# A change to a kernel

A Trainium2 kernel in raw Bass. Each change is traced through the code before it is run; then its result is given, and at the end why.

## The inputs

From the reference program:

~~~python
D_MODEL = 1024
BATCH = 1
SEQ = 512
DEPTH = 2
DEC_BATCH = 8
DEC_SEQ = 1
PAST_LEN = 4096
PAGE_SIZE = 128
N_META = 16
N_MIXERS = 2
N_RET_LAYERS = (DEPTH + 1) // 2
N_CONV_LAYERS = DEPTH // 2
RET_HEADS = 4
RET_DK = D_MODEL // RET_HEADS
RET_DV = 2 * RET_DK
RET_VDIM = RET_HEADS * RET_DV
RET_IN = 2 * D_MODEL + 2 * RET_VDIM
RET_CHUNK = 128
ROPE_BASE = 10000.0
CONV_DIM = D_MODEL
CONV_WIDTH = 3
D_FF = 2816
FFN_CONV_WIDTH = 3
NORM_EPS = 1e-6
GN_EPS = 1e-6
kernel_name = "retnet_shortconv_convffn_decoder_step"
_drawn_inputs = setup_inputs
def setup_inputs(seed: int = 0) -> dict:
    key = jax.random.key(seed)
    ks = jax.random.split(key, 20)
    nrm = jax.random.normal
    f32 = jnp.float32
    return {
        "x_prompt": nrm(ks[0], (BATCH, SEQ, D_MODEL), f32),
        "x_sample": nrm(ks[1], (DEC_BATCH, DEC_SEQ, D_MODEL), f32),
        "state_ret": 0.05 * nrm(ks[2], (N_RET_LAYERS, DEC_BATCH, RET_HEADS, RET_DK, RET_DV), f32),
        "state_conv": nrm(ks[3], (N_CONV_LAYERS, DEC_BATCH, CONV_WIDTH - 1, CONV_DIM), f32),
        "state_ffn": nrm(ks[4], (DEPTH, DEC_BATCH, FFN_CONV_WIDTH - 1, D_FF), f32),
        "meta_tokens": nrm(ks[5], (N_META, D_MODEL), f32),
        "norm_mix": 1.0 + 0.05 * nrm(ks[6], (DEPTH, D_MODEL), f32),
        "norm_ffn": 1.0 + 0.05 * nrm(ks[7], (DEPTH, D_MODEL), f32),
        "norm_final": 1.0 + 0.05 * nrm(ks[8], (D_MODEL,), f32),
        "w_ret_in": nrm(ks[9], (N_RET_LAYERS, D_MODEL, RET_IN), f32) * D_MODEL ** -0.5,
        "w_ret_out": nrm(ks[10], (N_RET_LAYERS, RET_VDIM, D_MODEL), f32) * RET_VDIM ** -0.5,
        "w_sc_in": nrm(ks[11], (N_CONV_LAYERS, D_MODEL, 3 * CONV_DIM), f32) * D_MODEL ** -0.5,
        "w_sc_conv": nrm(ks[12], (N_CONV_LAYERS, CONV_WIDTH, CONV_DIM), f32) * CONV_WIDTH ** -0.5,
        "w_sc_out": nrm(ks[13], (N_CONV_LAYERS, CONV_DIM, D_MODEL), f32) * CONV_DIM ** -0.5,
        "w_ffn_in": nrm(ks[14], (DEPTH, D_MODEL, 2 * D_FF), f32) * D_MODEL ** -0.5,
        "w_ffn_conv": nrm(ks[15], (DEPTH, FFN_CONV_WIDTH, D_FF), f32) * FFN_CONV_WIDTH ** -0.5,
        "b_ffn_conv": 0.02 * nrm(ks[16], (DEPTH, D_FF), f32),
        "w_ffn_out": nrm(ks[17], (DEPTH, D_FF, D_MODEL), f32) * D_FF ** -0.5,
    }
def setup_inputs(seed=0):
    import zlib
    import numpy as np
    out = dict(_drawn_inputs(seed))
    spreads = {}
    factors = {'b_ffn_conv': 3.849}
    for name, (base, spread) in spreads.items():
        noise = np.random.default_rng([zlib.crc32(name.encode()), seed]).standard_normal(out[name].shape)
        drawn = base * np.exp(spread * noise) if base else spread * noise
        out[name] = __import__('jax').numpy.asarray(drawn.astype(out[name].dtype))
    for name, factor in factors.items():
        out[name] = (out[name] * factor).astype(out[name].dtype)
    return out
~~~

## The kernel

This version passes the check below. Parts that the changes do not touch are left out, as marked.

~~~python
from contextlib import ExitStack
import numpy as np
import concourse.bass as bass
from concourse import mybir
F32 = mybir.dt.float32
F32R = mybir.dt.float32r
ACT = mybir.ActivationFunctionType
ALU = mybir.AluOpType
P = 128
D = 1024
KD = D // P
N_META, SEQ, NB = 16, 512, 8
TP = N_META + SEQ
T = TP + NB
HEADS, DK, DV = 4, 256, 512
VDIM = HEADS * DV
DFF = 2816
JF = DFF // P
# ... lines 19 to 24 left out
DEC_Q, DEC_ROW = N_LATE, 2 * N_LATE
DEC_STATE, DEC_TAIL, DEC_MASK = DEC_ROW + 5, DEC_ROW + 6, DEC_ROW + 30
DEC_STACK, DEC_ALL = DEC_MASK + 1, DEC_MASK + 25
TILE = 32
C_RET = 8
N_RET = T - C_RET
X_HALVES = ((0, C_RET + N_RET // 2), (C_RET + N_RET // 2, N_RET // 2))
N_SC = T - 12
UNIT = 1024
NR, NS = 2, 4
U_HEAD = 16
U_FFN_IN = [HEADS * U_HEAD, HEADS * U_HEAD + 44 + 22 + 24 + 8]
U_FFN_OUT = [u + 44 for u in U_FFN_IN]
U_SC_IN = U_FFN_OUT[0] + 22
# ... lines 39 to 45 stand in the diff
DOWN = PAIR_A + PAIR_B
XW_RET = X_SETUP + 8 * HEADS
XW_FFN = [XW_RET + 8, XW_RET + 24]
XW_SC = XW_RET + 16
N_CONST = 9
STACK_ZERO = N_CONST + 2
QL_ZERO = N_CONST + 3
ONES_SET = N_CONST + 5
Z_AT = (2, 4, 7, 8)
SEED = 3
FIN_A = (0, 256)
FIN_B = (256, 520)
FIN_SQ = (0, 1, 3, 4)
FIN_STAT = (6, 1, 7)
# ... lines 60 to 62 left out
def build(nc, io):
    ctx = ExitStack()
    def sem(name):
        return ctx.enter_context(nc.semaphore(name))
    def sb(name, shape, dt=F32, scope=ctx):
        return scope.enter_context(nc.sbuf_tensor(name, shape, dt))
    with ctx:
        X = sb("x_res", [P, KD, T])
        with ExitStack() as s0:
            YT = sb("y_t", [P, KD, 520], scope=s0)
# ... lines 73 to 80 left out
        CF = sb("ffn_consts", [P, JF, FF_ROWS])
# ... lines 82 to 95 left out
        with ExitStack() as s1:
            SQ = sb("x_squares", [P, KD, T], scope=s1)
        with ExitStack() as s2:
            with ExitStack() as s3:
                VH = sb("v_rows_hi", [P, 4, DV], F32R, scope=s3)
                VL = sb("v_rows_lo", [P, 4, DV], F32R, scope=s3)
            ZRH = sb("ret_z_hi", [P, 4, N_RET], F32R, scope=s2)
            ZRL = sb("ret_z_lo", [P, 4, N_RET], F32R, scope=s2)
            S = sb("states", [P, NB, 2 * DV], scope=s2)
            O = sb("q_k_or_out", [P, 4, T], scope=s2)
            Q, K = O[:, 0:2, :], O[:, 2:4, :]
            with ExitStack() as s6:
                V = sb("v_rows", [P, 5, DV], scope=s6)
                PR = sb("scores", [P, PCOL[4]], scope=s6)
                VS = sb("v_tail_stack", [P, DV], F32R, scope=s6)
            VB = sb("v_bcast", [P, NB, DV], scope=s2)
            KT = sb("k_tail_stack", [P, DK], F32R, scope=s2)
            with ExitStack() as s7:
                KNH = sb("k_rows_hi", [P, 4, DK], F32R, scope=s7)
                KNL = sb("k_rows_lo", [P, 4, DK], F32R, scope=s7)
            G = sb("gate", [P, 4 * N_RET], scope=s2)
            SE = sb("scores_end", [P, 24], scope=s2)
            SS = sb("scores_end_stack", [P, 24], F32R, scope=s2)
            SH = sb("sample_rows_hi", [P, DV], F32R, scope=s2)
            QG = sb("dec_q", [P, 2, NB], scope=s2)
            ONE_OF = sb("sample_ones", [P, 2, TILE], scope=s2)
            KD8 = sb("dec_k", [P, 2, NB], scope=s2)
            DEC = sb("decay", [P, DEC_ALL], scope=s2)
            QL = sb("late_q_decayed", [P, 2, N_LATE + NB], scope=s2)
            COS = sb("cos_r", [P, T], scope=s2)
# ... lines 126 to 134 stand in the diff
        const_in, ffn_in, tab_in = sem("const_in"), sem("ffn_in"), sem("tab_in")
        x_in = [sem(f"x_in{k}") for k in range(KD)]
        raw_in = [sem(f"raw_in{r}") for r in range(NR)]
        dec_in = sem("dec_in")
        s_in = [sem(f"s_in{b}") for b in range(NB)]
        s_out = [sem(f"s_out{b}") for b in range(NB)]
        v_sent, kv_sent, copied, sent = (
            sem("v_sent"), sem("kv_sent"), sem("copied"), sem("sent"))
        vb_in = [sem(f"vb_in{half}") for half in range(2)]
        head_stored, rows_seen = sem("head_stored"), sem("rows_seen")
        const_ready = sem("const_ready")
        unit_done = sem("unit_done")
        mix_in = sem("mix_in")
        part_in = [sem(f"first_part_in{n}") for n in range(2)]
# ... lines 149 to 174 left out
        g_rs, g_lin, z_mul, z_lo = sem("g_rs"), sem("g_lin"), sem("z_mul"), sem("ret_z_lo_ready")
# ... lines 176 to 178 left out
        ys_out, ys_sent = sem("ys_out"), sem("ys_sent")
# ... lines 180 to 199 left out
        w_all = io["w_units"]
        block = ctx.enter_context(nc.Block())
        @block.gpsimd
        def _(pool):
# ... lines 204 to 208 left out
            pool.memset(HL[:, KD * T:].bitcast(F32), 0.0).then_inc(const_ready, 1)
            pool.memset(HT[:], 0.0).then_inc(const_ready, 1)
            pool.memset(TMP[:, 3, 0:NB], 0.0).then_inc(const_ready, 1)
            pool.wait_ge(const_ready, 1)
            pool.affine_select(out=IDENT[:], in_=IDENT[:], compare_op=ALU.not_equal, fill=1.0, base=0,
                               pattern=[[-1, P]], channel_multiplier=1).then_inc(const_ready, 1)
            pool.memset(SEEDT[:, 0:1], 0.0).then_inc(unit_done, NS)
            pool.memset(SEEDT[:, 1:2], 0.0).then_inc(hi_ready, NR)
            pool.memset(SEEDT[:, 2:3], 0.0).then_inc(lo_ready, NR)
            pool.memset(SEEDT[:, 3:4], 0.0).then_inc(up_read, SEED)
            pool.memset(SEEDT[:, 4:5], 0.0).then_inc(sc_read, SEED)
            pool.memset(ONE_OF[:], 0.0).then_inc(const_ready, 1)
            pool.memset(KT[:].bitcast(F32), 0.0).then_inc(const_ready, 1)
            pool.memset(QL[:, :, N_LATE:], 0.0).then_inc(const_ready, 1)
# ... lines 223 to 230 stand in the diff
                need = m * i + (c + 1)
                sp.wait_ge(hi_ready, need)
                sp.wait_ge(lo_ready, need)
                if c == U_SC_IN + 4:
                    sp.sem_inc(head_stored, 1)
                src = w_all[bass.ds(m * i + c, 1)].rearrange("o p n -> (o p) n")
                sp.dma_start(RAW[:, c % NR, :], src).then_inc(raw_in[c % NR], 16)
            def in_heads(h, n):
                if 6 <= n <= 9:
                    sp.wait_ge(tail_read, 4 * h + (n - 5))
                load(n, U_HEAD, h)
            def x_tile(k):
                sp.dma_start(X[:, k, :], io["x_all"][:, k, :]).then_inc(x_in[k], 16)
            st_in = io["state_ret"][0].rearrange("b h (i e) v -> b h i (e v)", e=2)
            st_out = io["ret_s"][0].rearrange("b h (i e) v -> b h i (e v)", e=2)
            kv_dst = io["ret_p"][0, 0].rearrange("h (i e) v -> h i (e v)", e=2)
# ... lines 247 to 252 left out
            in_heads(0, 1)
            for k in range(4, KD):
                x_tile(k)
            in_heads(0, 2)
            sp.dma_start(COS[:], io["cos"]).then_inc(tab_in, 16)
            sp.dma_start(SIN[:], io["sin"]).then_inc(tab_in, 16)
            in_heads(0, 3)
            sp.dma_start(CD[:], io["model_consts"]).then_inc(const_in, 16)
            sp.dma_start(CF[:], io["ffn_consts"]).then_inc(ffn_in, 16)
            def ffn_in_unit(l, i, n):
                load(U_FFN_IN[l] + 4 * i + n)
            def next_unit(h, n):
                if h < HEADS - 1:
                    in_heads(h + 1, n)
                else:
                    ffn_in_unit(0, 0, n)
            def store_state(h, b):
                sp.wait_ge(s_upd, NB * h + (b + 1))
                sp.dma_start(st_out[b, h], S[:, b, :]).then_inc(s_out[b], 16)
            def head(h, first, last):
                def load_state(b):
# ... lines 274 to 290 stand in the diff
                sp.wait_ge(v_tail, 4 * h + 4)
                sp.dma_start(VSCR, V[16:24, 4, :]).then_inc(v_sent, 16)
                for n in range(11, 14):
# ... lines 294 to 316 stand in the diff
            for l in range(2):
# ... lines 318 to 329 stand in the diff
                    load(U_FFN_OUT[l] + n)
                    if n == 4:
                        sp.wait_ge(gf_kept, JF * (l + 1))
                        sp.dma_start(io["ffn_last"][l], GF[l][:].rearrange("p t j -> p (t j)")).then_inc(sent, 16)
            ffn_units(0)
            with sp.Fori(0, 4) as i:
                for n in range(6):
                    load(U_SC_IN + n, 6, i)
            for n in range(8):
                load(U_SC_OUT + n)
            sp.wait_ge(gc_kept, KD)
            sp.dma_start(io["conv_last"], GC[:].rearrange("p t j -> p (t j)")).then_inc(sent, 16)
            ffn_units(1)
            for b in range(4):
                sp.wait_ge(rows_dve, FIN_ROWS[b])
                sp.wait_ge(rows_act, FIN_ROWS[b])
                sp.dma_start(io["y_prompt"][0, P * b:P * (b + 1), :], YN[:, b, :]).then_inc(sent, 16)
            sp.wait_ge(copied, 48)
            sp.wait_ge(sent, 16 * (4 + 2 + 1))
            sp.wait_ge(ys_sent, 16)
        @block.tensor
        def _(pe):
            mm = pe.matmul
            def three(s, w, lhs, xh, xl, first, last):
                wh, wl = lhs
                for n, (a, b) in enumerate(((wh, xh), (wh, xl), (wl, xh))):
                    lo = 0
                    for half, at, n_col in spans(w):
                        out = mm(PS[:, 2 * s + half, at:at + n_col], a, b[:, lo:lo + n_col],
                                 start=first and n == 0, stop=last and n == 2)
# ... lines 360 to 425 left out
            def head(h, first, last):
# ... lines 427 to 440 left out
                def samples(b0):
# ... lines 442 to 448 left out
                for n in range(4, 8):
                    if n > 5:
                        samples(4 * (n - 6))
# ... lines 452 to 571 left out
                for p, kks in ((0, (0, 1)), (1, (0, 1)), (0, (2, 3)), (1, (2, 3)), (2, (0, 1, 2, 3)), (3, (0, 1, 2, 3))):
# ... lines 573 to 579 left out
                    for kk in kks:
                        if p == 0:
                            pe.wait_ge(z_lo, 4 * h + (kk + 1))
# ... lines 583 to 586 left out
            for h in range(HEADS):
                head(h, h == 0, h == HEADS - 1)
            def ffn(l, norm):
# ... lines 590 to 593 left out
                def body(i, first):
                    if first:
                        pe.wait_ge(x_written, x_all - 2)
                        pair_of_k(c0, PAIR_A, u0, w, h_ready=8 * norm, between=lambda: norm_statistic(norm, x_all, n_in))
                        pe.wait_ge(rstd, norm + 1)
                    else:
                        pe.wait_ge(up_read, 2 * i + (JF * l + SEED))
                        pair_of_k(c0, PAIR_A, u0, w, 4, i)
                        pe.wait_ge(gate_read, 2 * i + JF * l)
                    pair_of_k(c0 + 4, PAIR_B, u0 + 2, wo, 4, i)
                body(0, True)
                with pe.Fori(1, JF // 2) as i:
                    body(i, False)
                parts = ((0, 256, 256), (1, 0, 264)) if l == 1 else spans(wo)
                def down(t, c, j, kk, only=None):
                    at = kk * 512 + t * P
                    wh, wl = WH[:, c % NS, at:at + P], WL[:, c % NS, at:at + P]
                    for q, (a, z) in enumerate(((wh, ZH), (wh, ZL), (wl, ZH))):
                        lo = 0
                        for half, to, n_col in parts:
                            if only in (None, half):
                                out = mm(PS[:, 2 * DOWN[t] + half, to:to + n_col], a, z[:, j, lo:lo + n_col],
                                         start=j == 0 and q == 0, stop=j == JF - 1 and q == 2)
                            lo += n_col
                    return out
                for n in range(22 if l == 0 else 20):
# ... lines 620 to 625 left out
                    for kk, t in order:
                        j = 2 * v + kk
                        if g == 0 and t == 0:
                            pe.wait_ge(ff_lo, JF * l + 8 * l + j + 1)
                        if j == 0:
                            if g == 1:
                                pe.wait_ge(x_written, XW_FFN[l] - 8 + t + 1)
                            elif t == 0:
                                pe.wait_ge(up_read, JF * (l + 1) + SEED)
                            elif t >= 2:
                                pe.wait_ge(gate_read, JF * (l + 1) + t - 3)
# ... lines 637 to 642 left out
            def final(down):
# ... lines 644 to 652 left out
                def row_squares(tile, half, first=False, last=False):
                    for b in (2 * half, 2 * half + 1):
                        out = mm(PS[:, FIN_STAT[half], 300 + b:301 + b], TMP[:, tile, b * P:b * P + P], MEAN_D[:, 0:1],
                                 start=first and b == 2 * half, stop=last and b == 2 * half + 1)
                    return out
                def sample_squares(tile, first=False, last=False):
                    return mm(PS[:, FIN_STAT[2], 308:316], MEAN_D[:], TMP[:, tile, SEQ:SEQ + NB], start=first, stop=last)
# ... lines 660 to 665 left out
                for t in finish(1):
                    if t == 0:
# ... lines 668 to 671 left out
                        row_squares(FIN_SQ[3], 0, last=True).then_inc(fin_stat, 1)
# ... lines 673 to 687 left out
                row_squares(FIN_SQ[3], 1, last=True).then_inc(fin_stat, 1)
# ... lines 689 to 698 left out
                sample_squares(FIN_SQ[3], last=True).then_inc(fin_stat, 1)
            ffn(0, 1)
            w = N_SC // 2
            def sc_body(i, first):
                for pair in range(2):
                    for which in range(3):
                        slots = PAIRS[(pair + which) % 2]
                        n = pair * 6 + which * 2
                        if first and n == 0:
                            pe.wait_ge(x_written, XW_FFN[0] - 2)
                            pair_of_k(12, slots, U_SC_IN, w, h_ready=16,
                                      between=lambda: norm_statistic(2, XW_FFN[0], N_SC))
# ... lines 711 to 716 left out
            with pe.Fori(1, 2) as i:
                sc_body(i, False)
            for n in range(8):
# ... lines 720 to 728 left out
                for kk in range(4):
                    k = 4 * half + kk
                    if pair == 0:
                        pe.wait_ge(ff_lo, JF + k + 1)
                    for e in range(2):
                        out = three(slots[e], w, lhs_pair(c, kk, e), ZH[:, k, :], ZL[:, k, :], k == 0, k == KD - 1)
# ... lines 735 to 737 left out
        def _(act):
            fn = act.activation
            act.dma_start(MIX[:], io["mix_gain"].rearrange("p k o -> p (k o)")).then_inc(mix_in, 16)
            def split_hi(c, m=0, i=0):
                act.wait_ge(unit_done, m * i + (c + 1))
                rounds = c // NR + 1
                act.wait_ge(raw_in[c % NR], (16 * m // NR) * i + 16 * rounds)
                fn(WH[:, c % NS, :], RAW[:, c % NR, :], ACT.Copy).then_inc(hi_ready, 1)
# ... lines 746 to 777 left out
            split_hi(1)
# ... lines 779 to 785 left out
            split_hi(2)
            square_x(3)
            square_x(4)
            split_hi(3)
            for k in range(5, KD):
                square_x(k)
            split_hi(NS)
            fn(SEEDT[:, 6:7], EPST[:], ACT.Sqrt).then_inc(warm, 1)
            split_hi(NS + 1)
# ... lines 795 to 798 left out
            def outer(h, b):
                if b == 0:
                    act.wait_ge(z_mul, 8 * h + 8)
                if b in (0, NB // 2):
                    act.wait_ge(vb_in[b // (NB // 2)], 16 * h + 16)
                if b >= 2:
                    act.wait_ge(s_upd, 8 * h + (b - 1))
                for e in range(2):
                    at = (b % 2) * 1024 + e * DV
                    fn(G[:, at:at + DV], VB[:, b, :], ACT.Copy, scale=KD8[:, e, b:b + 1]).then_inc(samp_kv, 1)
            def head(h, first, last):
# ... lines 810 to 816 left out
                if first:
                    split_hi(2 + NS, U_HEAD, h)
                    fold(0)
                else:
                    split_hi(NS, U_HEAD, h)
                    split_hi(1 + NS, U_HEAD, h)
                    fold(0)
                    split_hi(2 + NS, U_HEAD, h)
                split_hi(3 + NS, U_HEAD, h)
                fold(4)
                split_hi(4 + NS, U_HEAD, h)
# ... lines 828 to 841 left out
                    act.wait_ge(prep_step, 12)
                act.wait_ge(knat_done, 2 * h + 1)
                for j in range(4):
                    src = PS[:, (6, 6, 7, 7)[j], (j % 2) * DK:(j % 2 + 1) * DK]
                    fn(KNH[:, j, :], src, ACT.Copy, scale=DEC[:, DEC_ROW + j:DEC_ROW + j + 1]).then_inc(kn_ready, 1)
                act.wait_ge(knat_done, 2 * h + 2)
                act.wait_ge(const_ready, STACK_ZERO)
                for at in (0, 64):
                    fn(KT[at:at + 16, :], PS[0:16, 3, 0:DK], ACT.Copy, scale=DEC[0:16, DEC_ROW + 4:DEC_ROW + 5]).then_inc(kt_hi, 1)
                act.wait_ge(v_tail, 4 * h + 4)
                act.wait_ge(vs_base, h + 1)
                for at in (0, 32):
                    fn(VS[at:at + 24, :], V[0:24, 4, :], ACT.Copy).then_inc(vs_hi, 1)
                act.wait_ge(p_ready, 5 * h + 5)
# ... lines 856 to 865 stand in the diff
                    act.wait_ge(inner_done, 4 * h + (dt + 1))
                    at = 1024 * INNER[dt] + CUT + C_RET
                    fn(O[:, dt, C_RET:], PS[:].rearrange("p b n -> p (b n)")[:, at:at + N_RET], ACT.Copy).then_inc(o_ready, 1)
                split_hi(8 + NS, U_HEAD, h)
                act.wait_ge(kv_sent, 16 * h + 16)
                for dt in range(4):
                    act.wait_ge(o_cent, 4 * h + (dt + 1))
                    fn(TMP[:, dt, 0:N_RET], O[:, dt, C_RET:], ACT.Square).then_inc(o_sq, 1)
                split_hi(9 + NS, U_HEAD, h)
                act.wait_ge(gstat_done, 2 * h + 2)
                root(3, N_RET // 2, halves(TMP[:, 4, 0:N_RET]), g_std)
                def silu(t):
                    act.wait_ge(g_lin, 4 * h + (t + 1))
                    g = G[:, t * N_RET:(t + 1) * N_RET]
                    fn(g, g, ACT.Silu).then_inc(g_silu, 1)
                def z_round(dt):
                    act.wait_ge(z_mul, 8 * h + Z_AT[dt])
                    fn(ZRH[:, dt, :], O[:, dt, C_RET:], ACT.Copy).then_inc(z_hi, 1)
                silu(0)
                silu(1)
                z_round(0)
                z_round(1)
                silu(2)
                silu(3)
                z_round(2)
                z_round(3)
                split_hi(10 + NS, U_HEAD, h)
                split_hi(11 + NS, U_HEAD, h)
# ... lines 894 to 901 stand in the diff
                            norm_tile(k, 1, C_RET, N_RET, D_FFN)
                if last:
                    split_hi(15 + NS, U_HEAD, h)
            for h in range(HEADS):
                head(h, h == 0, h == HEADS - 1)
# ... lines 907 to 920 stand in the diff
                        j = 2 * i + t
                        fn(TMP[:, 2 + t, 0:n_out - NB], TMP[:, t, 2:n_out - 6], ACT.Identity,
                           bias=CF[:, bass.ds(j, 1), FF_BIAS + l], scale=CF[:, bass.ds(j, 1), FF_CONV + 3 * l]).then_inc(conv_some, 1)
                        fn(TMP[:, 2 + t, n_out - NB:n_out], CF[:, bass.ds(j, 1), 16 * l:16 * l + NB].rearrange("p o b -> p (o b)"),
                           ACT.Copy).then_inc(conv_some, 1)
                    split_hi(u0 + 2 + NS, 4, i)
                    for t in range(2):
# ... lines 928 to 942 stand in the diff
                    if m % 11 == 10 and (g is not None or m == 10):
                        for k in range(4 * (m // 11), 4 * (m // 11) + 4):
                            act.wait_ge(x_written, XW_FFN[l] - 8 + k + 1)
                            norm_tile(k, norm_no, c, n, g)
                    c_u = U_FFN_OUT[l] + m + NS
                    if c_u < U_ALL:
                        split_hi(c_u)
            ffn(0, 1)
            down_norm(0, 2, 12, N_SC, D_MIX + 1)
            def sc_body(i, first):
                for pair in range(2):
                    for n in range(4):
                        split_hi(U_SC_IN + NS + 6 * pair + n, 12, i)
                        if first and pair == 0 and n == 0:
                            act.wait_ge(stat_done, 3)
                            root(3, N_SC // 2, halves(R[:, 12:]), rstd)
                    for t in range(2):
                        j = 4 * i + 2 * pair + t
                        act.wait_ge(sc_read, 12 * i + (SEED + 6 * pair + 3 + t))
                        fn(TMP[:, 2 + t, 2:N_SC - NB], TMP[:, t, 0:N_SC - NB - 2], ACT.Copy,
                           scale=CD[:, bass.ds(j, 1), D_CONV]).then_inc(conv_some, 1)
                        fn(TMP[:, 2 + t, N_SC - NB:N_SC], CD[:, bass.ds(j, 1), D_STATE:D_STATE + NB].rearrange("p o b -> p (o b)"),
                           ACT.Copy).then_inc(conv_some, 1)
                    for n in range(4, 6):
                        split_hi(U_SC_IN + NS + 6 * pair + n, 12, i)
                    for t in range(2):
                        act.wait_ge(sc_read, 12 * i + (SEED + 6 * pair + 5 + t))
                        fn(ZH[:, bass.ds(4 * i + 2 * pair + t, 1), :].rearrange("p o n -> p (o n)"), TMP[:, 2 + t, 0:N_SC],
                           ACT.Copy).then_inc(ff_hi, 1)
            sc_body(0, True)
            with act.Fori(1, 2) as i:
                sc_body(i, False)
            for n in range(8):
                split_hi(U_SC_OUT + NS + n)
# ... lines 977 to 1002 left out
            act.wait_ge(fin_rn, 1)
            act.wait_ge(fin_t, 2)
            fin_rows(0, 1, 2)
            for t in range(2, 4):
                fin_square(1, t)
                fin_scale(1, t)
            act.wait_ge(fin_t, 4)
            fin_rows(1, 1, 6)
            act.wait_ge(fin_stat, 2)
            fn(RN[:, 2:4], PS[:, FIN_STAT[1], 302:304], ACT.Sqrt, bias=EPST[:]).then_inc(fin_root, 1)
            act.wait_ge(fin_rn, 2)
            act.wait_ge(fin_t, 6)
            fin_rows(2, 1, 3)
            act.wait_ge(fin_t, 8)
# ... lines 1017 to 1022 stand in the diff
            def split_lo(c, m=0, i=0):
                dve.wait_ge(hi_ready, m * i + (NR + c + 1))
                tt(WL[:, c % NS, :], RAW[:, c % NR, :], WH[:, c % NS, :].bitcast(F32), ALU.subtract).then_inc(lo_ready, 1)
            def norm_tile(k, norm, c, n, g):
                if g is not None:
                    dve.wait_ge(h_hi, 8 * norm + k)
                    stt(h_cols(HL, k, c, n), X[:, k, c:c + n], CD[:, k, g:g + 1], h_cols(HH, k, c, n).bitcast(F32),
                        ALU.mult, ALU.subtract).then_inc(h_lo, 1)
                dve.wait_ge(h_sq, 8 * norm + k + 1)
                if k == 1:
                    tt(TMP[:, 2, 0:n], TMP[:, 0, 0:n], TMP[:, 1, 0:n], ALU.add).then_inc(ss_sum, 1)
                elif k > 1:
                    dve.wait_ge(ss_sum, 7 * norm + k - 1)
                    tt(TMP[:, 2, 0:n], TMP[:, 2, 0:n], TMP[:, k % 2, 0:n], ALU.add).then_inc(ss_sum, 1)
# ... lines 1037 to 1081 left out
            def prepare(dst, s0, s1, w0, w1, bias, n):
# ... lines 1083 to 1085 left out
                c = G[:, JF * NB:(JF + n) * NB].rearrange("p (j b) -> p j b", b=NB)
# ... lines 1087 to 1095 left out
            def prepare_all():
                dve.wait_ge(ffn_in, 16)
                for l in range(2):
                    st = CF[:, :, 16 * l:16 * l + 16].rearrange("p j (b r) -> p j r b", r=2)
                    w0 = FF_CONV + 3 * l
                    prepare(CF[:, :, 16 * l:16 * l + NB], st[:, :, 0, :], st[:, :, 1, :], CF[:, :, w0:w0 + 1],
                            CF[:, :, w0 + 1:w0 + 2], CF[:, :, FF_BIAS + l:FF_BIAS + l + 1], JF)
# ... lines 1103 to 1116 left out
            def update(h, b):
                dve.wait_ge(samp_kv, 16 * h + (2 * b + 2))
                at = (b % 2) * 1024
                stt(S[:, b, :], S[:, b, :], DEC[:, DEC_STATE:DEC_STATE + 1], G[:, at:at + 1024], ALU.mult, ALU.add).then_inc(s_upd, 1)
            def head(h, first, last):
# ... lines 1122 to 1241 left out
                def z_rest(dt):
                    dve.wait_ge(z_hi, 4 * h + (dt + 1))
                    tt(ZRL[:, dt, :], O[:, dt, C_RET:], ZRH[:, dt, :].bitcast(F32), ALU.subtract).then_inc(z_lo, 1)
# ... lines 1245 to 1262 left out
                gate_linear(3)
                z_product(2)
                z_product(3)
                z_rest(2)
                z_rest(3)
                split_lo(NS + 10, U_HEAD, h)
                split_lo(NS + 11, U_HEAD, h)
                for p in range(4):
                    dve.wait_ge(unit_done, U_HEAD * h + (NS + 13 + p))
                    for e in range(2):
                        x = halves(X[:, 2 * p + e, C_RET:])
                        tt(x, x, slot(PAIRS[p % 2][e], N_RET // 2), ALU.add).then_inc(x_written, 1)
                    if not (last and p == 3):
                        split_lo(NS + 12 + p, U_HEAD, h)
# ... lines 1277 to 1284 stand in the diff
                head(h, h == 0, h == HEADS - 1)
# ... lines 1286 to 1304 stand in the diff
                    split_lo(u0 + 1 + NS, 4, i)
                    for t in range(2):
                        j = 2 * i + t
                        dve.wait_ge(up_read, 2 * i + (JF * l + SEED + t + 1))
                        ts(GF[l][:, :, bass.ds(j, 1)].rearrange("p n o -> p (n o)"), TMP[:, t, n_in - 10:n_in], 1.0, None, ALU.mult).then_inc(gf_kept, 1)
                        dve.wait_ge(conv_some, 4 * i + ((2 * JF + 16) * l + 2 * t + 2))
                        stt(TMP[:, 2 + t, 0:n_out - NB], TMP[:, t, 3:n_out - 5], CF[:, bass.ds(j, 1), FF_CONV + 3 * l + 1],
                            TMP[:, 2 + t, 0:n_out - NB], ALU.mult, ALU.add).then_inc(conv_sum, 1)
                    for t in range(2):
                        j = 2 * i + t
                        dve.wait_ge(conv_sum, 4 * i + (2 * JF * l + 2))
                        stt(TMP[:, 2 + t, 0:n_out], TMP[:, t, 4:n_in], CF[:, bass.ds(j, 1), FF_CONV + 3 * l + 2],
                            TMP[:, 2 + t, 0:n_out], ALU.mult, ALU.add).then_inc(conv_sum, 1)
                    split_lo(u0 + 2 + NS, 4, i)
                    dve.wait_ge(conv_sum, 4 * i + (2 * JF * l + 4))
                    dve.wait_ge(unit_done, 4 * i + (u0 + NS + 4))
                    for t in range(2):
                        tt(halves(TMP[:, t, 4:n_in]), slot(PAIR_B[t], n_out // 2), halves(R[:, c0 + 4:]), ALU.mult).then_inc(gate_read, 1)
                    split_lo(u0 + 3 + NS, 4, i)
                    for t in range(2):
                        dve.wait_ge(gate_read, 2 * i + (JF * l + t + 1))
                        dve.wait_ge(ff_silu, 2 * i + (JF * l + t + 1))
                        tt(TMP[:, 2 + t, 0:n_out], TMP[:, 2 + t, 0:n_out], TMP[:, t, 4:n_in], ALU.mult).then_inc(ff_mul, 1)
                    for t in range(2):
                        dve.wait_ge(ff_hi, 2 * i + ((JF + 8) * l + t + 1))
# ... lines 1330 to 1337 stand in the diff
                for m in range(22):
                    c_u = U_FFN_OUT[l] + m + NS
                    if m % 11 == 10 and (g is not None or m == 10):
                        grp = m // 11
                        for t in range(5):
                            if t < 3:
                                dve.wait_ge(down_done, 6 * l + 3 * grp + t + 1)
                            elif t == 3:
                                dve.wait_ge(unit_done, c_u + 1)
                            if t < 4:
                                if l == 0:
                                    x, part = halves(X[:, t + 4 * grp, T - n_out:]), slot(DOWN[t], n_out // 2)
                                else:
                                    x = X[:, t, T - n_out:]
# ... lines 1352 to 1359 left out
            down_norm(0, 2, 12, N_SC, D_MIX + 1)
            R2 = TMP[:, 4, 0:N_SC]
            def sc_body(i, first):
                w = N_SC // 2
                for pair in range(2):
# ... lines 1365 to 1373 left out
                    else:
                        dve.wait_ge(ff_hi, 4 * i + (JF + 2 * pair))
                    dve.wait_ge(unit_done, 12 * i + (U_SC_IN + NS + n0 + 2))
                    for t in range(2):
                        tt(halves(TMP[:, t, 0:N_SC]), slot(PAIRS[pair][t], w), halves(R2), ALU.mult).then_inc(sc_read, 1)
# ... lines 1379 to 1382 left out
                    for t in range(2):
                        u = halves(TMP[:, t, 0:N_SC])
                        tt(u, u, slot(PAIRS[1 - pair][t], w), ALU.mult).then_inc(sc_read, 1)
                    for t in range(2):
                        j = 4 * i + 2 * pair + t
                        dve.wait_ge(sc_read, 12 * i + (SEED + n0 + 3 + t))
                        ts(GC[:, :, bass.ds(j, 1)].rearrange("p n o -> p (n o)"), TMP[:, t, N_SC - 10:N_SC], 1.0, None, ALU.mult).then_inc(gc_kept, 1)
                        dve.wait_ge(conv_some, 8 * i + (2 * JF + 4 * pair + 2 * t + 2))
                        a = TMP[:, 2 + t, 2:N_SC - NB]
                        stt(a, TMP[:, t, 1:N_SC - NB - 1], CD[:, bass.ds(j, 1), D_CONV + 1], a, ALU.mult, ALU.add).then_inc(sc_step, 1)
                    dve.wait_ge(sc_step, 12 * i + (2 + n0 + 2))
                    for t in range(2):
                        j = 4 * i + 2 * pair + t
                        a = TMP[:, 2 + t, 2:N_SC]
                        stt(a, TMP[:, t, 2:N_SC], CD[:, bass.ds(j, 1), D_CONV + 2], a, ALU.mult, ALU.add).then_inc(sc_step, 1)
                    dve.wait_ge(sc_step, 12 * i + (2 + n0 + 4))
                    for t in range(2):
                        a = TMP[:, 2 + t, 0:N_SC]
# ... lines 1401 to 1404 left out
                    for t in range(2):
                        a = halves(TMP[:, 2 + t, 0:N_SC])
                        tt(a, a, slot(PAIRS[pair][t], w), ALU.mult).then_inc(sc_read, 1)
                    split_lo(U_SC_IN + NS + n0 + 5, 12, i)
                    for t in range(2):
                        dve.wait_ge(ff_hi, 4 * i + (JF + 2 * pair + t + 1))
                        z = bass.ds(4 * i + 2 * pair + t, 1)
                        tt(ZL[:, z, :].rearrange("p o n -> p (o n)"), TMP[:, 2 + t, 0:N_SC],
                           ZH[:, z, :].rearrange("p o n -> p (o n)").bitcast(F32), ALU.subtract).then_inc(ff_lo, 1)
            sc_body(0, True)
            with dve.Fori(1, 2) as i:
                sc_body(i, False)
            for n in range(8):
                if n % 2 == 1:
                    dve.wait_ge(unit_done, U_SC_OUT + n + NS + 1)
                    for t in range(2):
                        x = halves(X[:, n - 1 + t, 12:])
                        tt(x, x, slot(PAIRS[(n // 2) % 2][t], N_SC // 2), ALU.add).then_inc(x_written, 1)
# ... lines 1423 to 1475 left out
            tt(YS[:], YT[:, :, SEQ:], R[:, 0:NB].rearrange("p (o b) -> p o b", o=1).broadcast_to(wide), ALU.mult).then_inc(ys_out, 1)
def shape_constants():
# ... lines 1478 to 1482 left out
    lg = np.log(1.0 - 2.0 ** (-5.0 - np.arange(HEADS)))
    p, n = np.arange(P), np.arange(TP)
    decay = np.zeros((HEADS, P, DEC_ALL), np.float32)
    diff = n[None, 0:N_LATE] - p[:, None]
    for h in range(HEADS):
# ... lines 1488 to 1500 left out
def weight_units(w_ret_in, w_ret_out, w_sc_in, w_sc_out, w_ffn_in, w_ffn_out):
# ... lines 1502 to 1506 left out
    for h in range(HEADS):
# ... lines 1508 to 1516 left out
    for l in range(2):
        for i in range(JF // 2):
# ... lines 1519 to 1535 left out
_OUTS = [("y_prompt", (1, SEQ, D)), ("y_sample", (P, KD * NB)), ("ret_p", (1, 1, HEADS, DK, DV)),
         ("ret_s", (1, NB, HEADS, DK, DV)), ("ffn_last", (2, P, 10 * JF)), ("conv_last", (P, 10 * KD)),
         ("ffn_s0", (2, NB, DFF)), ("conv_s0", (NB, D))]
def kernel(**inputs):
# ... lines 1540 to 1542 left out
    arrays, io = {}, {}
# ... lines 1544 to 1552 left out
    given.update(shape_constants())
    for name, a in given.items():
        a = np.ascontiguousarray(a)
        arrays[f"in_{name}_dram"] = a
        io[name] = nc.dram_tensor(f"in_{name}_dram", a.shape, mybir.dt.from_np(a.dtype), kind="ExternalInput").ap()
    for name, shape in _OUTS:
        io[name] = nc.dram_tensor(f"out_{name}_dram", shape, F32, kind="ExternalOutput").ap()
    build(nc, io)
    r = _run(nc, [arrays], core_ids=[0])
    out = {name: np.asarray(r.results[0][f"out_{name}_dram"]) for name, _ in _OUTS}
    ffn = out["ffn_last"].reshape(2, P, 10, JF).transpose(0, 2, 3, 1).reshape(2, 10, DFF)
    conv = out["conv_last"].reshape(P, 10, KD).transpose(1, 2, 0).reshape(10, D)
    y_sample = out["y_sample"].reshape(P, KD, NB).transpose(2, 1, 0).reshape(NB, 1, D)
    return (out["y_prompt"], y_sample, out["ret_p"], out["ret_s"],
            conv[None, None, 0:2], np.stack([out["conv_s0"], conv[2:]], axis=1)[None],
            ffn[:, None, 0:2], np.stack([out["ffn_s0"], ffn[:, 2:]], axis=2))
~~~

## The check

Each version is built for the chip and then run in the instruction-level simulator with its race detector on. The run must end, and the outputs must be finite and agree with the reference within bounds. A version can fail by a data race, a semaphore race, a deadlock, NaN or inf, wrong values, a read of memory that it has not written, or a refusal by the build. The simulator fills memory that was never written with NaN and refuses most reads of bytes that still belong to an earlier tile.

## Change 1, to the kernel above

~~~diff
--- before.py
+++ after.py
@@ -39,7 +39,8 @@
 U_SC_OUT = U_SC_IN + 24
 U_ALL = U_FFN_OUT[1] + 22
 X_SETUP = 0
-UPDATES = (((), (0, 1), (2, 3), (4, 5, 6, 7)), ((0, 1), (2, 3), (), ()))
+UPDATES = ((), (0, 1), (2, 3), (4, 5, 6, 7))
+FFN_UPDATES = ((0, 1, 2, 3), (4, 5, 6, 7))
 PAIR_A, PAIR_B = (1, 2), (0, 3)
 PAIRS = (PAIR_A, PAIR_B)
 INNER = (1, 2, 3, 1)
@@ -126,9 +127,10 @@
             SIN = sb("sin_r", [P, T], scope=s2)
         with ExitStack() as s4:
             ZH = sb("z_hi", [P, JF, N_SC], F32R, scope=s4)
-            ZL = sb("z_lo", [P, JF, N_SC], F32R, scope=s4)
             GF = [sb(f"ffn_last{l}", [P, 10, JF], scope=s4) for l in range(2)]
             GC = sb("conv_last", [P, 10, KD], scope=s4)
+            sb("z_gap", [P, 360], scope=s4)
+            ZL = sb("z_lo", [P, JF, N_SC], F32R, scope=s4)
         with ExitStack() as s5:
             YN = sb("y_rows", [P, 4, D], scope=s5)
             YS = sb("y_samples", [P, KD, NB], scope=s5)
@@ -223,8 +225,6 @@
             pool.wait_ge(const_ready, N_CONST + 1)
             for g in range(2):
                 pool.memset(ONE_OF[:, g, 24 + 4 * g:26 + 4 * g], 1.0).then_inc(const_ready, 1)
-            pool.wait_ge(ys_out, 1)
-            pool.dma_start(io["y_sample"], YS[:].rearrange("p k b -> p (k b)")).then_inc(ys_sent, 16)
         @block.sync
         def _(sp):
             def load(c, m=0, i=0):
@@ -274,17 +274,15 @@
                     if not first:
                         sp.wait_ge(s_out[b], 16 * h)
                     sp.dma_start(S[:, b, :], st_in[b, h]).then_inc(s_in[b], 16)
-                if not first:
-                    for b in range(4):
-                        load_state(b)
-                for n in range(4, 6):
-                    in_heads(h, n)
+                if first:
+                    for n in range(4, 6):
+                        in_heads(h, n)
                 if first:
                     sp.wait_ge(ss_sum, 7)
                 else:
                     sp.wait_ge(s_upd, NB * h)
                 sp.dma_start(DEC[:], io["decay"][h]).then_inc(dec_in, 16)
-                for b in range(0 if first else 4, NB):
+                for b in range(NB):
                     load_state(b)
                 for n in range(6, 11):
                     in_heads(h, n)
@@ -294,23 +292,24 @@
                     in_heads(h, n)
                 sp.wait_ge(kv_ready, h + 1)
                 sp.dma_start(kv_dst[h], KV).then_inc(kv_sent, 16)
+                in_heads(h, 14)
                 sp.wait_ge(v_sent, 16 * h + 16)
                 sp.wait_ge(inner_done, 4 * h + 4)
                 for half in range(2):
                     b = half * NB // 2
                     sp.dma_start(VB[:, b:b + NB // 2, :], VSCR[b:b + NB // 2, :].partition_broadcast(P)).then_inc(vb_in[half], 16)
-                for n in range(14, 16):
-                    in_heads(h, n)
-                for n in range(2):
+                in_heads(h, 15)
+                for n in range(4):
                     next_unit(h, n)
-                for p in range(4):
-                    for b in UPDATES[last][p]:
-                        store_state(h, b)
-                    if p in (1, 2):
-                        next_unit(h, 1 + p)
                 if last:
-                    ffn_in_unit(0, 1, 0)
-                    for b in range(4, NB):
+                    for n in range(2):
+                        ffn_in_unit(0, 1, n)
+                else:
+                    for p in (1, 2):
+                        for b in UPDATES[p]:
+                            store_state(h, b)
+                        next_unit(h, 3 + p)
+                    for b in UPDATES[3]:
                         store_state(h, b)
             for h in range(HEADS):
                 head(h, h == 0, h == HEADS - 1)
@@ -318,12 +317,16 @@
                 sp.dma_start(io["ffn_s0"][l], io["state_ffn"][l, :, 1, :]).then_inc(copied, 16)
             sp.dma_start(io["conv_s0"], io["state_conv"][0, :, 1, :]).then_inc(copied, 16)
             def ffn_units(l):
-                if l == 1:
-                    for n in range(4):
-                        ffn_in_unit(l, 0, n)
-                for n in range(1 if l == 0 else 0, 4):
-                    ffn_in_unit(l, 1, n)
-                with sp.Fori(2, JF // 2) as i:
+                if l == 0:
+                    for i in range(2):
+                        ffn_in_unit(l, i + 1, 2)
+                        for b in FFN_UPDATES[i]:
+                            store_state(HEADS - 1, b)
+                        ffn_in_unit(l, i + 1, 3)
+                        if i == 0:
+                            for n in range(2):
+                                ffn_in_unit(l, 2, n)
+                with sp.Fori(3 if l == 0 else 0, JF // 2) as i:
                     for n in range(4):
                         load(U_FFN_IN[l] + n, 4, i)
                 for n in range(22):
@@ -856,10 +859,10 @@
                 act.wait_ge(ss_set, 1)
                 for at in (0, 64):
                     fn(SS[at:at + 24, :], SE[0:24, :], ACT.Copy).then_inc(ss_hi, 1)
-                split_hi(5 + NS, U_HEAD, h)
                 for e in range(2):
                     act.wait_ge(mid_done, 2 * h + e + 1)
                     fn(KM[:, e * DV:(e + 1) * DV], PS[:, 6 + e, :], ACT.Copy).then_inc(mid_ready, 1)
+                split_hi(5 + NS, U_HEAD, h)
                 split_hi(6 + NS, U_HEAD, h)
                 split_hi(7 + NS, U_HEAD, h)
                 for dt in range(4):
@@ -894,8 +897,9 @@
                 for p in range(4):
                     if not (last and p == 3):
                         split_hi(12 + p + NS, U_HEAD, h)
-                    for b in UPDATES[last][p]:
-                        outer(h, b)
+                    if not last:
+                        for b in UPDATES[p]:
+                            outer(h, b)
                     if last:
                         for k in (2 * p, 2 * p + 1):
                             act.wait_ge(x_written, XW_RET - 8 + k + 1)
@@ -907,14 +911,13 @@
             def ffn(l, norm_no):
                 c0, n_in = (8, 528) if l == 0 else (12, 524)
                 n_out, u0 = n_in - 4, U_FFN_IN[l]
-                def body(i, first):
+                def body(i, first, samples=()):
                     split_hi(u0 + NS, 4, i)
                     if first:
                         act.wait_ge(stat_done, norm_no + 1)
                         root(3, n_in // 2, halves(R[:, c0:]), rstd)
-                    if first and l == 0:
-                        for b in range(4, NB):
-                            outer(HEADS - 1, b)
+                    for b in samples:
+                        outer(HEADS - 1, b)
                     split_hi(u0 + 1 + NS, 4, i)
                     for t in range(2):
                         act.wait_ge(up_read, 2 * i + (JF * l + SEED + t + 1))
@@ -928,15 +931,16 @@
                         act.wait_ge(conv_sum, 4 * i + (2 * JF * l + 3 + t))
                         fn(TMP[:, 2 + t, 0:n_out], TMP[:, 2 + t, 0:n_out], ACT.Silu).then_inc(ff_silu, 1)
                     split_hi(u0 + 3 + NS, 4, i)
-                    if first and l == 0:
-                        for b in range(NB):
-                            act.wait_ge(s_out[b], 16 * HEADS)
                     for t in range(2):
                         act.wait_ge(ff_mul, 2 * i + (JF * l + t + 1))
                         fn(ZH[:, bass.ds(2 * i + t, 1), 0:n_out].rearrange("p o n -> p (o n)"), TMP[:, 2 + t, 0:n_out],
                            ACT.Copy).then_inc(ff_hi, 1)
-                body(0, True)
-                with act.Fori(1, JF // 2) as i:
+                body(0, True, FFN_UPDATES[0] if l == 0 else ())
+                if l == 0:
+                    body(1, False, FFN_UPDATES[1])
+                    for b in range(NB):
+                        act.wait_ge(s_out[b], 16 * HEADS)
+                with act.Fori(2 if l == 0 else 1, JF // 2) as i:
                     body(i, False)
             def down_norm(l, norm_no, c, n, g):
                 for m in range(22):
@@ -1017,6 +1021,8 @@
             fin_rows(3, 1, 5)
             act.wait_ge(fin_stat, 3)
             fn(R[:, 0:NB], PS[:, FIN_STAT[2], 308:316], ACT.Sqrt, bias=EPST[:]).then_inc(fin_root, 1)
+            act.wait_ge(ys_out, 1)
+            act.dma_start(io["y_sample"], YS[:].rearrange("p k b -> p (k b)")).then_inc(ys_sent, 16)
         @block.vector
         def _(dve):
             tt, ts, stt = dve.tensor_tensor, dve.tensor_scalar, dve.scalar_tensor_tensor
@@ -1277,8 +1283,9 @@
                     if last:
                         for k in (2 * p, 2 * p + 1):
                             norm_tile(k, 1, C_RET, N_RET, D_FFN)
-                    for b in UPDATES[last][p]:
-                        update(h, b)
+                    if not last:
+                        for b in UPDATES[p]:
+                            update(h, b)
                 if last:
                     split_lo(NS + 15, U_HEAD, h)
             for h in range(HEADS):
@@ -1286,19 +1293,18 @@
             def ffn(l, norm_no):
                 c0, n_in = (8, 528) if l == 0 else (12, 524)
                 n_out, w, u0 = n_in - 4, n_in // 2, U_FFN_IN[l]
-                def body(i, first):
+                def body(i, first, samples=()):
                     split_lo(u0 + NS, 4, i)
                     if first:
                         dve.wait_ge(rstd, norm_no + 1)
                         dve.reciprocal(R[:, c0:], R[:, c0:]).then_inc(r_ready, 1)
                         dve.wait_ge(r_ready, norm_no + 1)
-                        if l == 0:
-                            for b in range(4, NB):
-                                update(HEADS - 1, b)
                         if l == 1:
                             dve.wait_ge(ff_hi, JF + 8)
                     else:
                         dve.wait_ge(ff_hi, 2 * i + (JF + 8) * l)
+                    for b in samples:
+                        update(HEADS - 1, b)
                     dve.wait_ge(unit_done, 4 * i + (u0 + NS + 2))
                     for t in range(2):
                         tt(halves(TMP[:, t, 0:n_in]), slot(PAIR_A[t], w), halves(R[:, c0:]), ALU.mult).then_inc(up_read, 1)
@@ -1330,8 +1336,10 @@
                         z = bass.ds(2 * i + t, 1)
                         tt(ZL[:, z, 0:n_out].rearrange("p o n -> p (o n)"), TMP[:, 2 + t, 0:n_out],
                            ZH[:, z, 0:n_out].rearrange("p o n -> p (o n)").bitcast(F32), ALU.subtract).then_inc(ff_lo, 1)
-                body(0, True)
-                with dve.Fori(1, JF // 2) as i:
+                body(0, True, FFN_UPDATES[0] if l == 0 else ())
+                if l == 0:
+                    body(1, False, FFN_UPDATES[1])
+                with dve.Fori(2 if l == 0 else 1, JF // 2) as i:
                     body(i, False)
             def down_norm(l, norm_no, c, n, g):
                 n_out = 524 - 4 * l
~~~

### Trace

1. Hunks in order.
 - `UPDATES` becomes one tuple; `FFN_UPDATES` splits samples 0-3 and 4-7.
 - Scope s4 becomes `ZH`, `GF[0]`, `GF[1]`, `GC`, a 360-column `z_gap`, `ZL`.
 - The `y_sample` DMA moves from pool to act (`ys_out`, `ys_sent`).
 - sp `head`: units 4 and 5 are loaded ahead, all eight states load after `DEC`, and units 14 and 15 straddle the `VB` broadcasts. For the last head the stores move into `ffn_units(0)`, whose loop starts at 3.
 - act `head`: `split_hi(5 + NS)` goes after the `KM` copies. The last head loses its `outer` calls.
 - act `ffn`: `samples` in bodies 0 and 1, the `s_out` waits after body 1, loop from 2.
 - dve: the same move for `update`.

2. Sample numbering, head 3. Body 0 runs `update(3, 0..3)`, taking `s_upd` to 28; body 1 runs 4..7, reaching 32. `store_state(3, b)` waits for 24 + b + 1. `outer` for b ≥ 2 waits `s_upd` at 24 + b - 1, which the previous updates supply. At b = 0 it waits `z_mul` 32 and `vb_in[0]` 64, and at b = 4 `vb_in[1]` 64. The counts agree. For heads 0-2, `UPDATES` gives 0-1, 2-3, 4-7 on all three engines.

3. Can the sp order deadlock with the new stores? The last head issues FFN units (0,0..3), (1,0), (1,1); then `ffn_units(0)` issues (1,2), stores 0-3, (1,3), (2,0), (2,1), (2,2), stores 4-7, (2,3); `Fori` begins at 3. No unit is skipped or doubled. act body 0 reaches its samples after splitting unit (1,0), already issued. Body 1 reaches its samples after splitting (2,0), issued after stores 0-3, which need only body 0's updates. Unit (2,2) needs a raw slot freed by the split of (2,0), at the start of body 1. No cycle.

4. Earlier heads. `next_unit(h, 0..3)`, then `next_unit(h, 4)` and `(h, 5)` replace the non-first loads of units 4 and 5, so each is loaded once. `load_state(b)` waits `s_out[b]` at 16h, and `DEC` is reloaded after `s_upd` 8h. Closed by those waits.

5. act's `KM` copies move before `split_hi(5 + NS)`. Could PE need that split before `mid_done`? PE's lines there are left out; this stays unresolved and carries no verdict. The act DMA of `YS` waits `ys_out` 1, and sp's final `ys_sent` 16 is met.

6. Memory of s4 against s2. Both scopes open at the same level after earlier ones close, so they start at one base. Offsets in bytes per partition in s2: `ZRH` 4·528·4 = 8448, so 0..8448; `ZRL` ..16896; `S` 8·1024·4 = 32768, so 16896..49664; `O` 8576, ..58240; `VB` 16384, ..74624. Sample b of `S` starts at 16896 + 4096b, so sample 7 is 45568..49664.

7. s4: N_SC = 524, `ZH` 22·524·4 = 46112, so 0..46112. Bodies 0 and 1 write blocks j = 0..3, bytes 0..8384, inside `ZRH`. The first block reaching `S` is j = 8 (16768..18864), written at i = 4, after act's `s_out` waits. `ZH` closes.

8. `ZL` start: two `GF` of 880, `GC` 320, gap 1440. Unpadded that gives 49632; with each tensor padded to 32 bytes, 46112 + 896 + 896 + 320 + 1440 = 49664, exactly the end of `S`. The gap evidently targets that. Blocks 0..3 then end at 58048, inside `O`, so `VB` is untouched until i = 2, by which time body 1's `outer` reads preceded DVE's updates through `samp_kv`. `ZL` closes if the padding holds.

9. Where do `GF` and `GC` now lie? `GF[0]` begins at 46112 and ends at 46992. Sample 7 of `S` is 45568..49664, so `GF[0]` lies wholly inside `S[:, 7, :]`, with or without 32-byte padding. Formerly `GF` began after `ZL`, at 92224, far past `S`.

10. Who writes `GF[0]`, and when? DVE body: `dve.wait_ge(up_read, 2 * i + (JF * l + SEED + t + 1))`, then `ts(GF[l][:, :, bass.ds(j, 1)]...)`. In body 0 this writes columns j = 0, 1 of ten rows (46112 + 88n + 4j), on every partition. `S[:, 7, :]` then holds its head-3 input, to be read by `update(3, 7)` in body 1. Does any wait hold the write until `s_out[7]`? The waits before it are `hi_ready`, `rstd`, `r_ready`, `samp_kv` (samples 0-3), `unit_done`, `up_read`: none concerns store 7. act's `s_out` loop stands after body 1 and gates only what comes behind it, later `ff_hi` included.

11. Body 1: DVE runs `update(3, 7)`, taking `s_upd` to 32. sp then issues `sp.dma_start(st_out[b, h], S[:, b, :])` for b = 7. DVE meanwhile proceeds to `up_read` and writes `GF[0]` columns 2 and 3 at 46120 + 88n. The DMA reads those bytes. DVE's next steps wait on `unit_done`, `hi_ready`, `up_read` and `conv_some`, none of which follows `s_out[7]`. The read of sample 7 and this write are unordered. By the DMA page of the Trainium skill, only the full completion increment shows that a transfer is finished, and DVE has not received it, even through act, before this write.

12. The same overlap spoils values: `update(3, 7)` multiplies body 0's `GF` columns by the state decay, so `ret_s` for sample 7 of head 3 receives foreign numbers, and `GF[0]` columns 0 and 1 are overwritten by the update, damaging `ffn_last`. Both are finite.

13. Weighing. The schedule, counts, `ZH` and `ZL` hold. The moved `GF[0]` shares bytes with a state live until its store. Wrong values are certain at the end, but the unordered DVE write beside the state-7 store (and the shared bytes in general) should be reported by the race detector during the run, before outputs are compared. The forecast is a data race, with wrong values as the alternative.

Verdict before the run: it fails with a data race (chance of passing: 6 in 100).

### Result

The version read memory that it had not written, or went out of bounds.

~~~text
RuntimeError: Attempt to read data for sbuf tensor states (id: 30) accessed memory that's potentially conflicting with
  - ffn_last0 (line 69, 
~~~

## Trying a fix

Steps 9 to 12 found it. The printed part of the message names `states`, which is `S`, against `ffn_last0`, which is `GF[0]`; id 30 and line 69 belong to those two entries, and the rest is cut. `GF[0]` needs bytes outside live `S`, without moving `ZL`.

~~~diff
--- before.py
+++ after.py
@@ -127,6 +127,7 @@
             SIN = sb("sin_r", [P, T], scope=s2)
         with ExitStack() as s4:
+            GF = [sb("ffn_last0", [P, 10, JF], scope=s4)]
             ZH = sb("z_hi", [P, JF, N_SC], F32R, scope=s4)
-            GF = [sb(f"ffn_last{l}", [P, 10, JF], scope=s4) for l in range(2)]
+            GF.append(sb("ffn_last1", [P, 10, JF], scope=s4))
             GC = sb("conv_last", [P, 10, KD], scope=s4)
             sb("z_gap", [P, 360], scope=s4)
@@ -1301,4 +1302,5 @@
                         dve.wait_ge(r_ready, norm_no + 1)
                         if l == 1:
+                            dve.wait_ge(sent, 32)
                             dve.wait_ge(ff_hi, JF + 8)
                     else:
~~~

`GF[0]` takes bytes 0..880 of the dead `ZRH`; `ZL` stays at 49664 and the total is unchanged. `ZH` blocks 0..3 end at 9280, below `S`. `YN` later covers `GF[0]`, so DVE waits for both earlier `sent` stores, and `ff_mul` carries that to act. `GF[1]` and `GC` are first written after the state stores. The 32-byte padding and the left-out PE order near the moved `KM` copies remain risks. Chance of passing: 83 in 100.

The patched version passed the check.

The run confirms the placement: `GF[0]` leaves `S` and the check passes, though the patched version was not run on a chip. It cures the fault. The wait for `sent` at 32 was not tested alone. Since `conv_last` shares `sent`, DVE waits for that store too before the second FFN's first products. A wait for 48 nearer the `YN` writes may be another place; those writes are in left-out lines, and this was not run.

## Why change 1 failed

The rule that decides the case is the check's own: it refuses most reads of bytes that now belong to another tensor. The reader is likely `update(HEADS - 1, b)` for b = 7 in body 1, because the store of sample 7 waits for its `s_upd`. Before the change `GF` stood after `ZL`, clear of `S`. A chip would be harmed by the code's own order: the state would be updated from `GF` values, and the update would overwrite `GF[0]`. That is not run.

The trace in hindsight. Steps 6 to 10 reached the cause. Step 13 failed in ranking it: it took "the unordered DVE write beside the state-7 store" as the first report. That store waits for `s_upd` 32, which `update(3, 7)` itself raises. The update's read of `S[:, 7, :]` therefore comes before the store on every schedule, and body 0's `GF[0]` write comes before that read on the same DVE stream. Step 12 described this very read but treated it only as wrong values.

The race of step 11 is a real second hazard: no wait holds body 1's write of columns 2 and 3 until `s_out[7]`. No run shows it, as the simulator stopped earlier. The patched version does not have it, since `GF[0]` no longer shares bytes with `S`. `GF[1]` and `GC` still lie there, but DVE writes them only after waits on `ff_hi` that follow act's `s_out` waits.

To carry over. When a change reorders tensors in a reused scope or delays the last use of the old tensor, add up both layouts in bytes. Then find the first read of the old tensor, ordered after the new one's write, whose bytes still belong to the new one: under this check most such reads are reported as a conflict, even if a race on the same bytes follows, unless an earlier fault stops the run.
